# A change to a kernel

A Trainium2 kernel in Tile. Each change is traced through the code before it is run; then its result is given, and at the end why.

## The inputs

From the reference program:

~~~python
D_MODEL = 2048
BATCH = 1
SEQ = 256
DEPTH = 2
NORM_EPS = 1e-6
MIX_WIDTH = D_MODEL
CONV_CH = MIX_WIDTH // 2
CONV_K = 3
GLA_HEADS = 4
GLA_DV = (MIX_WIDTH // 2) // GLA_HEADS
GLA_DK = GLA_DV // 2
GLA_GATE_RANK = 16
GLA_GATE_TEMP = 16.0
GLA_CHUNK = 64
ATTN_HEADS = 16
ATTN_HEAD_DIM = D_MODEL // ATTN_HEADS
DILATED_GROUPS = ((128, 1), (512, 4), (2048, 16))
ATTN_BLOCK = 128
D_FF = 4 * D_MODEL
N_EVEN = (DEPTH + 1) // 2
N_ODD = DEPTH // 2
IN_SIZES = (CONV_CH, CONV_CH, CONV_CH, GLA_HEADS * GLA_DK, GLA_HEADS * GLA_DK,
            GLA_HEADS * GLA_DV, GLA_HEADS * GLA_DV, GLA_GATE_RANK)
IN_OFFSETS = tuple(int(v) for v in np.cumsum(IN_SIZES)[:-1])
IN_COLS = sum(IN_SIZES)
kernel_name = "hybrid_conv_gla_dilated_trunk"
_first_inputs = setup_inputs
_narrow_inputs = setup_inputs
~~~

The reference program's inputs, by name, type and shape:

~~~text
x: float32 [1, 256, 2048]
norm_mix_g: float32 [2, 2048]
norm_mlp_g: float32 [2, 2048]
final_norm_g: float32 [2048]
hyb_w_in: float32 [1, 2048, 6160]
conv_w: float32 [1, 3, 1024]
gla_w_gate2: float32 [1, 16, 512]
gla_b_gate: float32 [1, 512]
gla_norm_g: float32 [1, 256]
hyb_w_out: float32 [1, 2048, 2048]
attn_w_qkv: float32 [1, 2048, 6144]
attn_w_o: float32 [1, 2048, 2048]
mlp_w1: float32 [2, 2048, 8192]
mlp_w2: float32 [2, 8192, 2048]
~~~

## The kernel

This version passes the check below.

~~~python
import math
from collections import deque
from contextlib import ExitStack
import numpy as np
import concourse.bass as bass
import concourse.tile as tile
from concourse import mybir
from concourse._compat import with_exitstack
F32 = mybir.dt.float32
F32R = mybir.dt.float32r
U8 = mybir.dt.uint8
AF = mybir.ActivationFunctionType
OP = mybir.AluOpType
AX = mybir.AxisListType
P = 128
T = 256
D = 2048
NK = D // P
HEADS = 16
DH = 128
GH = 4
DK = 128
DV = 256
CONV = 1024
DFF = 8192
NCHUNK = 4
EPS = 1e-6
C_MIX0, C_MLP0, C_MIX1, C_MLP1, C_FIN = 0, 16, 32, 48, 64
C_CONV = 80
C_GLA = 104
N_VEC = 106
class Group:
    def __init__(self, src, first, n, kind, rhs, evac, korder=None):
        self.src, self.first, self.n, self.kind = src, first, n, kind
        self.rhs, self.evac, self.korder = rhs, evac, korder
        self.ps = {}
@with_exitstack
def trunk_kernel(ctx: ExitStack, tc, xin, vecs, w_in, w_gate, w_gate2, w_out, w_qkv, w_o, w1, w2,
                 cmat, dlmat, masks, out):
    nc = tc.nc
    pe, dve, act = nc.tensor, nc.vector, nc.scalar
    PSUM = bass.MemoryType.PSUM
    const = ctx.enter_context(tc.tile_pool(name="const", bufs=1))
    wts = ctx.enter_context(tc.tile_pool(name="wts", bufs=1))
    tmp = ctx.enter_context(tc.tile_pool(name="tmp", bufs=2))
    psum = ctx.enter_context(tc.tile_pool(name="psum", bufs=8, space=PSUM))
    ctx.enter_context(tc.manual_schedule())
    RAW, WB, LA = 6, 4, 3
    def bank(name):
        return psum.tile([P, 512], F32, tag="ps", name=name)
    vec = const.tile([P, N_VEC], F32, name="vec")
    cm = const.tile([P, 2, P], F32, name="cm")
    ident, cums = cm[:, 0, :], cm[:, 1, :]
    ones = const.tile([P, 1], F32, name="ones")
    x = const.tile([P, NK, T], F32, name="x")
    gpool = tc.alloc_tile_pool(name="gla", bufs=1)
    msk = gpool.tile([P, 8, P], U8, name="msk")
    wg2 = gpool.tile([P, 512], F32, name="wg2")
    ap_ = {}
    def end_gla():
        while bg:
            advance()
        gpool.release()
        ap_["p"] = ctx.enter_context(tc.tile_pool(name="att", bufs=2, reuse_waits="tile"))
        ap_["dl"] = ap_["p"].tile([P, 2, 384], F32, bufs=1, name="dl")
        act.dma_start(ap_["dl"], dlmat)
    act.dma_start(vec, vecs)
    dve.memset(ones, 1.0)
    steps = []
    def add(g):
        for i in range(g.n):
            steps.append((g, i))
    raws, his, los = {}, {}, {}
    def load(s):
        g, i = steps[s]
        raws[s] = wts.tile([P, 1024], F32, tag="raw", bufs=RAW, name=f"raw{s}")
        nc.sync.dma_start(raws[s], g.src[g.first + i])
    def split(s):
        r = raws.pop(s)
        h = his[s] = wts.tile([P, 1024], F32R, tag="wh", bufs=WB, name=f"wh{s}")
        lo = los[s] = wts.tile([P, 1024], F32R, tag="wl", bufs=WB, name=f"wl{s}")
        act.activation(h, r, AF.Copy)
        dve.tensor_tensor(lo, r, h.bitcast(F32), op=OP.subtract)
    def mm(out_, lhsT, rhs, start, stop):
        pe.matmul(out_, lhsT=lhsT, rhs=rhs, start=start, stop=stop, skip_group_check=True)
    def sub_a(g, i, j, wh, wl):
        if j not in g.ps:
            g.ps[j] = bank(f"acc{j}")
        p = g.ps[j]
        for kk in range(2):
            n = 2 * i + kk
            rhs = g.rhs(n)
            c = slice(kk * 512 + j * P, kk * 512 + (j + 1) * P)
            mm(p, wh[:, c], rhs, n == 0, False)
            mm(p[:, T:], wl[:, c], rhs[:, :T], False, n == 15)
    def sub_b(g, i, j, wh, wl):
        tt, kk = divmod(j, 2)
        if tt not in g.ps:
            g.ps[tt] = bank(f"accv{tt}")
        p = g.ps[tt]
        n = 2 * i + kk
        a = g.rhs(n)
        hi, lo = a[:, tt * P:(tt + 1) * P], a[:, T + tt * P:T + (tt + 1) * P]
        c = slice(kk * 512, (kk + 1) * 512)
        mm(p, hi, wh[:, c], n == 0, False)
        mm(p, lo, wh[:, c], False, False)
        mm(p, hi, wl[:, c], False, n == 15)
    def sub_g(g, i, j, wh, wl):
        if 0 not in g.ps:
            g.ps[0] = bank("accg")
        p = g.ps[0]
        for kk in range(2 * j, 2 * j + 2):
            n = 8 * i + kk
            rhs = g.rhs(n)
            c = slice(kk * P, (kk + 1) * P)
            mm(p, wh[:, c], rhs, n == 0, False)
            mm(p[:, T:], wl[:, c], rhs[:, :T], False, n == 15)
    bg = deque()
    def advance():
        if bg:
            gen, every = bg[0]
            if next(gen, 0) == 0:
                bg.popleft()
    def spawn(gen):
        bg.append((gen, 1))
    def zipped(gens, gap):
        gens = list(gens)
        while gens:
            for g_ in list(gens):
                if next(g_, 0) == 0:
                    gens.remove(g_)
                else:
                    yield 1
                for _ in range(gap):
                    yield 1
    xs = {}
    def scale_split(k, col):
        t = const.tile([P, 2 * T], F32R, tag=f"xs{k}", name=f"xs{k}")
        g_ = vec[:, col + k:col + k + 1]
        act.activation(t[:, :T], x[:, k, :], AF.Copy, scale=g_)
        dve.scalar_tensor_tensor(t[:, T:], x[:, k, :], g_, t[:, :T].bitcast(F32),
                                 op0=OP.mult, op1=OP.subtract)
        xs[k] = t
    ssq = {}
    def square_sum(k):
        sq = tmp.tile([P, T], F32, tag="sq", name="sq")
        if k == 0:
            ssq["a"] = const.tile([P, T], F32, tag="ssq", bufs=2, name="ssq")
            act.activation(ssq["a"], x[:, k, :], AF.Square)
        else:
            act.activation(sq, x[:, k, :], AF.Square)
            dve.tensor_tensor(ssq["a"], ssq["a"], sq, op=OP.add)
    R = {}
    def rsqrt_cols(dst, src, scale, n):
        v = tmp.tile([P, 8], F32, tag="rv", name="rv")[:, :n]
        a = tmp.tile([P, 8], F32, tag="ra", name="ra")[:, :n]
        dve.tensor_scalar(v, src, scale, EPS, op0=OP.mult, op1=OP.add)
        act.activation(a, v, AF.Sqrt)
        dve.reciprocal(dst, a)
        dve.tensor_tensor(a, dst, dst, op=OP.mult)
        dve.tensor_tensor(a, a, v, op=OP.mult)
        dve.tensor_scalar(a, a, -0.5, 1.5, op0=OP.mult, op1=OP.add)
        dve.tensor_tensor(dst, dst, a, op=OP.mult)
    def norm_factor():
        a = ssq["a"]
        p = bank("pss")
        for tt in range(2):
            pe.matmul(p[:, tt:tt + 1], lhsT=a[:, tt * P:(tt + 1) * P], rhs=ones,
                      start=True, stop=True)
        yield 1
        c = R["c"] = const.tile([P, 2], F32, tag="rc", bufs=2, name="rc")
        rsqrt_cols(c, p[:, :2], 1.0 / D, 2)
        yield 1
        yield 1
        p = bank("prb")
        for tt in range(2):
            pe.matmul(p[:, tt * P:(tt + 1) * P], lhsT=c[:, tt:tt + 1].to_broadcast([P, P]),
                      rhs=ident, start=True, stop=True)
        yield 1
        b = R["b"] = const.tile([P, T], F32, tag="rb", bufs=2, name="rb")
        act.activation(b, p[:, :T], AF.Copy)
        yield 1
    def total(p, tag="u"):
        t = tmp.tile([P, T], F32, tag="t", bufs=3, name="t")
        act.activation(t, p[:, :T], AF.Copy)
        u = tmp.tile([P, T], F32, tag=tag, bufs=4, name=tag)
        dve.tensor_tensor(u, p[:, T:], t, op=OP.add)
        return u
    def split_into(t, v):
        act.activation(t[:, :T], v, AF.Copy)
        dve.tensor_tensor(t[:, T:], v, t[:, :T].bitcast(F32), op=OP.subtract)
    later = deque()
    def flush():
        while later:
            later.popleft()()
    def residual(k, p, col=None, last=False):
        dve.tensor_tensor(x[:, k, :], x[:, k, :], p[:, :T], op=OP.add)
        dve.tensor_tensor(x[:, k, :], x[:, k, :], p[:, T:], op=OP.add)
        if col is not None:
            def rest():
                if last:
                    xf[k] = const.tile([P, T], F32, tag=f"xs{k}", name=f"xf{k}")
                    act.activation(xf[k], x[:, k, :], AF.Copy,
                                   scale=vec[:, col + k:col + k + 1])
                else:
                    scale_split(k, col)
                square_sum(k)
                if k == NK - 1 and not last:
                    spawn(norm_factor())
            later.append(rest)
    ys = {}
    def y_tile(k):
        ys[k] = const.tile([P, 2 * T], F32R, tag=f"ys{k}", name=f"ys{k}")
        return ys[k]
    gl = {}
    def evac_qk(pair):
        def f(j, p):
            if j == 0:
                gl["q", pair] = gpool.tile([P, 2, T], F32, tag="gq", bufs=2, name="gq")
                gl["k", pair] = gpool.tile([P, 2, T], F32, tag="gk", bufs=2, name="gk")
            u = total(p)
            def rest():
                if j < 2:
                    dve.scalar_tensor_tensor(gl["q", pair][:, j, :], u, DK ** -0.5, R["b"],
                                             op0=OP.mult, op1=OP.mult)
                else:
                    dve.tensor_tensor(gl["k", pair][:, j - 2, :], u, R["b"], op=OP.mult)
                    if j == 3:
                        gl["qk_done", pair] = True
            later.append(rest)
        return f
    def evac_v(store, i):
        def f(tt, p):
            if tt == 0:
                store[i] = (ap_["p"] if ap_ else gpool).tile([P, 2, 512], F32, tag="v", bufs=2, name="v")
            act.activation(store[i][:, tt, :], p, AF.Copy, scale=R["c"][:, tt:tt + 1])
        return f
    def evac_glow(j, p):
        t = total(p)
        ga = gl["ga"] = gpool.tile([32, T], F32, tag="ga", bufs=1, name="ga")
        dve.memset(ga, 1.0)
        dve.tensor_tensor(ga[:16, :], t[:16, :], R["b"][:16, :], op=OP.mult)
        spawn(gates())
    def gates():
        yield 1
        la = gl["la"] = gpool.tile([P, 2, 512], F32, tag="la", bufs=1, name="la")
        for tt in range(2):
            p = bank("pz")
            pe.matmul(p, lhsT=gl["ga"][:17, tt * P:(tt + 1) * P], rhs=wg2[:17, :],
                      start=True, stop=True)
            yield 1
            e = gpool.tile([P, 512], F32, tag="e", name="e")
            act.activation(e, p, AF.Abs)
            act.activation(e, e, AF.Exp, scale=-1.0)
            act.activation(e, e, AF.Ln, bias=1.0)
            dve.scalar_tensor_tensor(la[:, tt, :], p, 0.0, e, op0=OP.min, op1=OP.subtract)
            yield 1
    def gla_pair(pair):
        q, k = gl["q", pair], gl["k", pair]
        la = gl["la"]
        p = bank("pg")
        for h in range(2):
            for tt in range(2):
                c = (2 * pair + h) * P
                pe.matmul(p[:, h * T + tt * P:h * T + (tt + 1) * P], lhsT=la[:, tt, c:c + P],
                          rhs=cums, start=True, stop=True)
        yield 1
        G = gpool.tile([P, 2, T], F32, tag="G", name="G")
        act.activation(G.rearrange("p h t -> p (h t)"), p, AF.Copy)
        yield 1
        AT = gpool.tile([P, 4, P], F32, tag="AT", name="AT")
        dve.memset(AT, 0.0)
        off = gpool.tile([P, 2, P], F32, tag="off", name="off")
        E, W, PS = {}, {}, {}
        def halves(t, b):
            v = t.rearrange("p h (n s b) -> p (h n) s b", s=2, b=b)
            return v[:, :, 0, :], v[:, :, 1, :]
        def expo(lv):
            b = 1 << lv
            e = E[lv] = gpool.tile([P, 2, T], F32, tag="E", bufs=2, name="E")
            if b <= 64:
                g0, g1 = halves(G, b)
                e0, e1 = halves(e, b)
                mid = g0[:, :, b - 1:b].to_broadcast([P, T // b, b])
                dve.tensor_tensor(e0, mid, g0, op=OP.subtract)
                if b < 64:
                    dve.tensor_tensor(e1, g1, mid, op=OP.subtract)
                else:
                    dve.tensor_copy(e1, g1)
            else:
                for h in range(2):
                    g_, e_ = G[:, h, :], e[:, h, :]
                    dve.tensor_scalar(e_[:, 64:128], g_[:, 64:128], -1.0, g_[:, 127:128],
                                      op0=OP.mult, op1=OP.add)
                    dve.tensor_scalar(e_[:, 0:64], g_[:, 0:64], -1.0, g_[:, 63:64],
                                      op0=OP.mult, op1=OP.add)
                    dve.tensor_scalar(e_[:, 0:64], e_[:, 0:64], g_[:, 127:128], None, op0=OP.add)
                    dve.tensor_copy(e_[:, 128:192], g_[:, 128:192])
                    dve.tensor_scalar(e_[:, 192:256], g_[:, 192:256], g_[:, 191:192], None,
                                      op0=OP.add)
            act.activation(e, e, AF.Exp)
        def weigh(lv):
            b = 1 << lv
            w = W[lv] = gpool.tile([P, 2, T], F32, tag="W", bufs=2, name="W")
            e = E.pop(lv)
            for s, src in ((0, k), (1, q)):
                dve.tensor_tensor(halves(w, b)[s], halves(e, b)[s], halves(src, b)[s], op=OP.mult)
        def score(lv):
            p = PS[lv] = bank("psc")
            for h in range(2):
                if lv == 7:
                    w = W[lv]
                    pe.matmul(p[:, h * P:(h + 1) * P], lhsT=w[:, h, :P], rhs=w[:, h, P:],
                              start=True, stop=True)
                else:
                    for tt in range(2):
                        c = slice(tt * P, (tt + 1) * P)
                        l, r = (k, q) if lv < 0 else (W[lv], W[lv])
                        pe.matmul(p[:, (2 * h + tt) * P:(2 * h + tt + 1) * P], lhsT=l[:, h, c],
                                  rhs=r[:, h, c], start=True, stop=True)
        def merge(lv):
            p = PS.pop(lv)
            W.pop(lv, None)
            if lv == 7:
                act.activation(off.rearrange("p h t -> p (h t)"), p[:, :T], AF.Copy)
            else:
                m = msk[:, lv + 1, :].unsqueeze(1).to_broadcast([P, 4, P])
                dve.copy_predicated(AT, m, p.rearrange("p (b t) -> p b t", b=4))
        for st in range(-1, 11):
            if 0 <= st < 8:
                expo(st)
            if 0 <= st - 1 < 8:
                weigh(st - 1)
                yield 1
            if -1 <= st - 2 < 8:
                score(st - 2)
                yield 1
            if st == 1:
                pass
            if -1 <= st - 3 < 8:
                merge(st - 3)
                yield 1
        yield 1
        v = gl["v"][pair]
        for h in range(2):
            po = bank("po")
            for dvt in range(2):
                c = slice(h * DV + dvt * P, h * DV + (dvt + 1) * P)
                o_ = po[:, dvt * T:(dvt + 1) * T]
                mm(o_[:, :P], v[:, 0, c], AT[:, 2 * h, :], True, True)
                mm(o_[:, P:], v[:, 0, c], off[:, h, :], True, False)
                mm(o_[:, P:], v[:, 1, c], AT[:, 2 * h + 1, :], False, True)
                yield 1
            sq = gpool.tile([P, 2, T], F32, tag="E", bufs=2, name="osq")
            act.activation(sq.rearrange("p d t -> p (d t)"), po, AF.Square)
            yield 1
            yield 1
            pss = bank("pos")
            for tt in range(2):
                for dvt in range(2):
                    mm(pss[:, tt:tt + 1], sq[:, dvt, tt * P:(tt + 1) * P], ones, dvt == 0,
                       dvt == 1)
            yield 1
            rc = tmp.tile([P, 2], F32, tag="orc", name="orc")
            rsqrt_cols(rc, pss[:, :2], 1.0 / DV, 2)
            yield 1
            yield 1
            prb = bank("porb")
            for tt in range(2):
                pe.matmul(prb[:, tt * P:(tt + 1) * P], lhsT=rc[:, tt:tt + 1].to_broadcast([P, P]),
                          rhs=ident, start=True, stop=True)
            yield 1
            rb = gpool.tile([P, T], F32, tag="orb", bufs=1, name="orb")
            act.activation(rb, prb[:, :T], AF.Copy)
            y = gpool.tile([P, 2, T], F32, tag="W", bufs=2, name="oy")
            dve.tensor_tensor(y, po.rearrange("p (d t) -> p d t", d=2),
                              rb.unsqueeze(1).to_broadcast([P, 2, T]), op=OP.mult)
            for dvt in range(2):
                n = (2 * pair + h) * 2 + dvt
                dve.tensor_tensor(y[:, dvt, :], y[:, dvt, :], gl["r", n], op=OP.mult)
                split_into(y_tile(8 + n), y[:, dvt, :])
                yield 1
    def evac_r(half):
        def f(j, p):
            u = total(p)
            n = 4 * half + j
            def rest():
                r = gl["r", n] = gpool.tile([P, T], F32, tag=f"r{n}", bufs=1, name=f"r{n}")
                dve.tensor_tensor(u, u, R["b"], op=OP.mult)
                act.activation(r, u, AF.Silu)
                act.activation(r, r, AF.Copy, scale=vec[:, C_GLA + n % 2:C_GLA + n % 2 + 1])
            later.append(rest)
        return f
    cv = {}
    def evac_conv(which, half):
        def f(j, p):
            n = 4 * half + j
            if which == "c":
                t = tmp.tile([P, T], F32, tag="t", bufs=3, name="t")
                act.activation(t, p[:, :T], AF.Copy)
                u = cv[n] = gpool.tile([P, T], F32, tag=f"cc{j}", bufs=1, name=f"cc{j}")
                dve.tensor_tensor(u, p[:, T:], t, op=OP.add)
                return
            u = total(p)
            def rest_x():
                dve.tensor_tensor(u, u, cv[n], op=OP.mult)
                dve.tensor_tensor(u, u, R["b2"], op=OP.mult)
                y = cv[n]
                w = [vec[:, C_CONV + i * 8 + n:C_CONV + i * 8 + n + 1] for i in range(3)]
                dve.tensor_scalar(y, u, w[2], None, op0=OP.mult)
                for s in (1, 2):
                    dve.scalar_tensor_tensor(y[:, s:], u[:, :T - s], w[2 - s], y[:, s:],
                                             op0=OP.mult, op1=OP.add)
            def rest_b():
                dve.tensor_tensor(u, u, R["b"], op=OP.mult)
                dve.tensor_tensor(u, u, cv[n], op=OP.mult)
                split_into(y_tile(n), u)
            later.append(rest_x if which == "x" else rest_b)
        return f
    at = {}
    def evac_aqk(pair):
        def f(j, p):
            if j == 0:
                at["q", pair] = ap_["p"].tile([P, 2, T], F32, tag="gq", name="aq")
                at["k", pair] = ap_["p"].tile([P, 2, T], F32, tag="gk", name="ak")
            u = total(p)
            def rest():
                dst = at["q" if j < 2 else "k", pair][:, j % 2, :]
                dve.tensor_tensor(dst, u, R["b"], op=OP.mult)
                if j == 3:
                    spawn(zipped([head(2 * pair), head(2 * pair + 1)], 1))
            later.append(rest)
        return f
    def head(h):
        q, k = at["q", h // 2][:, h % 2, :], at["k", h // 2][:, h % 2, :]
        v = at["v"][h // 4]
        vc = slice((h % 4) * DH, (h % 4 + 1) * DH)
        slope = 2.0 ** (-8.0 * (h + 1) / HEADS)
        bias = ap_["p"].tile([P, 384], F32, tag="bias", name="bias")
        dve.scalar_tensor_tensor(bias, ap_["dl"][:, 0, :], slope, ap_["dl"][:, 1, :], op0=OP.mult, op1=OP.add)
        ps = bank("pqk")
        pe.matmul(ps[:, :P], lhsT=q[:, :P], rhs=k[:, :P], start=True, stop=True)
        pe.matmul(ps[:, P:384], lhsT=q[:, P:], rhs=k, start=True, stop=True)
        yield 1
        st = ap_["p"].tile([P, 3, P], F32, tag="st", name="st")
        sf = st.rearrange("p b t -> p (b t)")
        dve.scalar_tensor_tensor(sf, ps[:, :384], DH ** -0.5, bias, op0=OP.mult, op1=OP.add)
        nm = ap_["p"].tile([P, 3], F32, tag="nm", name="nm")
        dve.tensor_reduce(nm, st, axis=AX.X, op=OP.max, negate=True)
        dve.tensor_tensor(nm[:, 1:2], nm[:, 1:2], nm[:, 2:3], op=OP.min)
        z = ap_["p"].tile([P, 2], F32, tag="z", name="z")
        act.activation(sf[:, :P], sf[:, :P], AF.Exp, bias=nm[:, 0:1], accum_out=z[:, 0:1])
        act.activation(sf[:, P:], sf[:, P:], AF.Exp, bias=nm[:, 1:2], accum_out=z[:, 1:2])
        yield 1
        dve.reciprocal(z, z)
        dve.tensor_scalar(sf[:, :P], sf[:, :P], z[:, 0:1], None, op0=OP.mult)
        dve.tensor_scalar(sf[:, P:], sf[:, P:], z[:, 1:2], None, op0=OP.mult)
        yield 1
        pt = bank("ppt")
        for b in range(3):
            pe.transpose(pt[:, b * P:(b + 1) * P], st[:, b, :], ident)
        yield 1
        pT = ap_["p"].tile([P, 384], F32, tag="pT", name="pT")
        act.activation(pT, pt[:, :384], AF.Copy)
        yield 1
        po = bank("pao")
        mm(po[:, :T], v[:, 0, vc], pT[:, :T], True, False)
        mm(po[:, P:T], v[:, 1, vc], pT[:, T:], False, True)
        yield 1
        y = y_tile(h)
        split_into(y, po[:, :T])
        yield 1
    hs = {}
    def evac_h(i):
        def f(j, p):
            u = total(p)
            n = 4 * i + j
            def rest():
                dve.tensor_tensor(u, u, R["b"], op=OP.mult)
                dve.scalar_tensor_tensor(u, u, 0.0, u, op0=OP.max, op1=OP.mult)
                hs[n] = const.tile([P, 2 * T], F32R, tag=f"ys{n}", name=f"hs{n}")
                split_into(hs[n], u)
            later.append(rest)
        return f
    xf = {}
    def add_mlp(layer, col, last=False):
        per = DFF // NCHUNK // 512
        for c in range(NCHUNK):
            for i in range(per):
                g = (layer * NCHUNK + c) * per + i
                add(Group(w1, g * 8, 8, "a", lambda n: xs[n], evac_h(i)))
            for i in range(4):
                g = (layer * NCHUNK + c) * 4 + i
                fin = c == NCHUNK - 1
                add(Group(w2, g * 8, 8, "a", lambda n: hs[n],
                          lambda j, p, i=i, fin=fin: residual(
                              4 * i + j, p, col if fin else None, last and fin)))
    YORDER = [0, 1, 2, 3, 8, 9, 10, 11, 12, 13, 14, 15, 4, 5, 6, 7]
    gl["v"], at["v"] = {}, {}
    X = lambda n: xs[n]
    triggers = {}
    add(Group(w_in, 0, 8, "a", X, evac_r(0)))
    add(Group(w_in, 8, 8, "a", X, evac_r(1)))
    add(Group(w_gate, 0, 2, "g", X, evac_glow))
    for pair in range(2):
        add(Group(w_in, 16 + 16 * pair, 8, "a", X, evac_qk(pair)))
        add(Group(w_in, 24 + 16 * pair, 8, "b", X, evac_v(gl["v"], pair)))
        triggers[len(steps)] = lambda pair=pair: spawn(zipped([gla_pair(pair)], 1))
    for half in range(2):
        for i, which in enumerate("cxb"):
            add(Group(w_in, 48 + 8 * (3 * half + i), 8, "a", X, evac_conv(which, half)))
    for i in range(4):
        add(Group(w_out, 8 * i, 8, "a", lambda n: ys[YORDER[n]],
                  lambda j, p, i=i: residual(4 * i + j, p, C_MLP0)))
    triggers[len(steps)] = end_gla
    add_mlp(0, C_MIX1)
    for quad in range(4):
        add(Group(w_qkv, 24 * quad, 8, "b", X, evac_v(at["v"], quad)))
        for s in range(2):
            add(Group(w_qkv, 24 * quad + 8 + 8 * s, 8, "a", X, evac_aqk(2 * quad + s)))
    for i in range(4):
        add(Group(w_o, 8 * i, 8, "a", lambda n: ys[n],
                  lambda j, p, i=i: residual(4 * i + j, p, C_MLP1)))
    add_mlp(1, C_FIN, last=True)
    for i in range(8):
        nc.sync.dma_start(x[:, 2 * i:2 * i + 2, :], xin[:, 2 * i:2 * i + 2, :])
        if i < RAW:
            load(i)
    act.dma_start(cm, cmat)
    act.dma_start(wg2[:17, :], w_gate2)
    for i in range(2):
        m = gpool.tile([P, 2, T], F32, tag="E", bufs=2, name="mload")
        mf = m.rearrange("p h t -> p (h t)")
        act.dma_start(mf, masks[:, 512 * i:512 * (i + 1)])
        dve.tensor_copy(msk[:, 4 * i:4 * i + 4, :].rearrange("p m t -> p (m t)"), mf)
    for s in range(LA):
        for k in (2 * s, 2 * s + 1):
            scale_split(k, C_MIX0)
        split(s)
        load(s + RAW)
    for k in range(2 * LA, NK):
        scale_split(k, C_MIX0)
    for k in range(NK):
        square_sum(k)
    def first_norm():
        yield from norm_factor()
        b2 = R["b2"] = const.tile([P, T], F32, name="rb2")
        dve.tensor_tensor(b2, R["b"], R["b"], op=OP.mult)
        yield 1
    spawn(first_norm())
    SUB = {"a": (sub_a, 4), "b": (sub_b, 4), "g": (sub_g, 4)}
    for s, (g, i) in enumerate(steps):
        if s in triggers:
            flush()
            triggers[s]()
        if s + LA < len(steps):
            split(s + LA)
        if s + LA + RAW < len(steps):
            load(s + LA + RAW)
        f, n = SUB[g.kind]
        wh, wl = his.pop(s), los.pop(s)
        for j in range(n):
            f(g, i, j, wh, wl)
            flush()
            if i == g.n - 1:
                if g.kind == "a":
                    g.evac(j, g.ps.pop(j))
                elif g.kind == "b" and j % 2 == 1:
                    g.evac(j // 2, g.ps.pop(j // 2))
                elif g.kind == "g" and j == n - 1:
                    g.evac(0, g.ps.pop(0))
            advance()
    flush()
    while bg:
        advance()
    for _ in norm_factor():
        pass
    for k in range(NK):
        eng = nc.gpsimd if k % 4 == 3 else dve
        eng.tensor_tensor(xf[k], xf[k], R["b"], op=OP.mult)
        nc.sync.dma_start(out[:, k, :], xf[k])
def _blocks(w):
    n = w.shape[1] // 512
    return np.ascontiguousarray(
        w.reshape(8, 2, P, n, 512).transpose(3, 0, 2, 1, 4)).reshape(n * 8, P, 1024)
def _constants():
    i = np.arange(P)
    cm = np.zeros((P, 2, P), np.float32)
    cm[:, 0] = np.eye(P)
    cm[:, 1] = ((i[:, None] <= i[None, :]) & (i[:, None] // 64 == i[None, :] // 64)) / 16.0
    dl = np.zeros((P, 2, 3, P), np.float32)
    for b, (q0, k0) in enumerate(((0, 0), (P, 0), (P, P))):
        d = (q0 + i)[:, None] - (k0 + i)[None, :]
        n = (d >= 0) * ((d <= 128) * 1 + (d % 4 == 0) * 1 + (d % 16 == 0) * 1)
        dl[:, 0, b] = np.where(n > 0, -d, 0)
        dl[:, 1, b] = np.where(n > 0, np.log(np.maximum(n, 1)), -1e30)
    m = np.zeros((P, 8, P), np.float32)
    m[:, 0] = np.eye(P)
    for lv in range(7):
        b = 1 << lv
        same = i[:, None] // (2 * b) == i[None, :] // (2 * b)
        m[:, lv + 1] = same & ((i[:, None] // b) % 2 == 0) & ((i[None, :] // b) % 2 == 1)
    return cm, dl.reshape(P, 2, 384), m.reshape(P, 1024)
def _layout(x, norm_mix_g, norm_mlp_g, final_norm_g, hyb_w_in, conv_w, gla_w_gate2, gla_b_gate,
            gla_norm_g, hyb_w_out, attn_w_qkv, attn_w_o, mlp_w1, mlp_w2):
    f = lambda a: np.asarray(a)
    col = lambda v: f(v).reshape(-1, P).T
    a = {}
    a["xin"] = np.ascontiguousarray(f(x)[0].T.reshape(NK, P, T).transpose(1, 0, 2))
    a["vecs"] = np.ascontiguousarray(np.concatenate(
        [col(norm_mix_g[0]), col(norm_mlp_g[0]), col(norm_mix_g[1]), col(norm_mlp_g[1]),
         col(final_norm_g), col(conv_w[0][0]), col(conv_w[0][1]), col(conv_w[0][2]),
         col(gla_norm_g[0])], axis=1))
    w = f(hyb_w_in[0])
    ab, ac, ax, q, k, v, r, g = np.split(w, np.cumsum([1024] * 3 + [512] * 2 + [1024] * 2), axis=1)
    parts = [r]
    for pr in range(2):
        c = slice(pr * 256, pr * 256 + 256)
        parts += [q[:, c], k[:, c], v[:, pr * 512:pr * 512 + 512]]
    for h in range(2):
        c = slice(h * 512, h * 512 + 512)
        parts += [ac[:, c], ax[:, c], ab[:, c]]
    a["w_in"] = _blocks(np.concatenate(parts, axis=1))
    gp = np.zeros((2, P, 8, P), np.float32)
    gp[..., :16] = g.reshape(2, 8, P, 16).transpose(0, 2, 1, 3)
    a["w_gate"] = gp.reshape(2, P, 1024)
    a["w_gate2"] = np.concatenate([f(gla_w_gate2[0]), f(gla_b_gate[0])[None]], axis=0)
    wo = f(hyb_w_out[0]).reshape(NK, P, D)
    a["w_out"] = _blocks(wo[[0, 1, 2, 3, 8, 9, 10, 11, 12, 13, 14, 15, 4, 5, 6, 7]].reshape(D, D))
    w = f(attn_w_qkv[0])
    parts = []
    for quad in range(4):
        parts.append(w[:, 4096 + quad * 512:4096 + quad * 512 + 512])
        for s in range(2):
            c = quad * 512 + s * 256
            parts += [w[:, c:c + 256], w[:, 2048 + c:2048 + c + 256]]
    a["w_qkv"] = _blocks(np.concatenate(parts, axis=1))
    a["w_o"] = _blocks(f(attn_w_o[0]))
    a["w1"] = np.concatenate([_blocks(f(mlp_w1[l])) for l in range(2)])
    a["w2"] = np.concatenate([_blocks(f(mlp_w2[l]).reshape(NCHUNK, D, D)[c])
                              for l in range(2) for c in range(NCHUNK)])
    a["cmat"], a["dlmat"], a["masks"] = _constants()
    return a
_ORDER = ["xin", "vecs", "w_in", "w_gate", "w_gate2", "w_out", "w_qkv", "w_o", "w1", "w2",
          "cmat", "dlmat", "masks"]
def kernel(**inputs):
    import concourse.bacc as bacc
    from concourse.bass_utils import run_bass_kernel_spmd
    nc = bacc.Bacc("TRN2", target_bir_lowering=False, num_devices=1)
    arrays = {n: np.ascontiguousarray(v) for n, v in _layout(**inputs).items()}
    aps = {n: nc.dram_tensor(n, arrays[n].shape, mybir.dt.from_np(arrays[n].dtype),
                             kind="ExternalInput").ap() for n in _ORDER}
    out = nc.dram_tensor("out_dram", (P, NK, T), F32, kind="ExternalOutput").ap()
    with tile.TileContext(nc) as tc:
        trunk_kernel(tc, **aps, out=out)
    r = run_bass_kernel_spmd(nc, [arrays], core_ids=[0])
    o = r.results[0]["out_dram"]
    return np.ascontiguousarray(o.transpose(2, 1, 0)).reshape(1, T, D)
~~~

## The check

Each version is built for the chip and then run in the instruction-level simulator with its race detector on. The run must end, and the outputs must be finite and agree with the reference within bounds. A version can fail by a data race, a semaphore race, a deadlock, NaN or inf, wrong values, a read of memory that it has not written, or a refusal by the build. The simulator fills memory that was never written with NaN and refuses most reads of bytes that still belong to an earlier tile. Tile gives a tile its slot at its first write; tiles of one tag take their slots in the order in which the code first writes them, while other ready work may be reordered; a deadlock over slots is found when the kernel is built.

## Change 1, to the kernel above

~~~diff
--- before.py
+++ after.py
@@ -45,7 +45,7 @@
     tmp = ctx.enter_context(tc.tile_pool(name="tmp", bufs=2))
     psum = ctx.enter_context(tc.tile_pool(name="psum", bufs=8, space=PSUM))
     ctx.enter_context(tc.manual_schedule())
-    RAW, WB, LA = 6, 4, 3
+    RAW, WB, LA = 4, 5, 4
     def bank(name):
         return psum.tile([P, 512], F32, tag="ps", name=name)
     vec = const.tile([P, N_VEC], F32, name="vec")
@@ -115,24 +115,20 @@
             c = slice(kk * P, (kk + 1) * P)
             mm(p, wh[:, c], rhs, n == 0, False)
             mm(p[:, T:], wl[:, c], rhs[:, :T], False, n == 15)
-    bg = deque()
+    bg = []
+    clock = [0]
     def advance():
-        if bg:
-            gen, every = bg[0]
-            if next(gen, 0) == 0:
-                bg.popleft()
-    def spawn(gen):
-        bg.append((gen, 1))
-    def zipped(gens, gap):
-        gens = list(gens)
-        while gens:
-            for g_ in list(gens):
-                if next(g_, 0) == 0:
-                    gens.remove(g_)
+        clock[0] += 1
+        for item in bg:
+            if item[1] <= clock[0]:
+                wait = next(item[0], None)
+                if wait is None:
+                    bg.remove(item)
                 else:
-                    yield 1
-                for _ in range(gap):
-                    yield 1
+                    item[1] = clock[0] + wait
+                return
+    def spawn(gen, after=1):
+        bg.append([gen, clock[0] + after])
     xs = {}
     def scale_split(k, col):
         t = const.tile([P, 2 * T], F32R, tag=f"xs{k}", name=f"xs{k}")
@@ -170,8 +166,7 @@
         yield 1
         c = R["c"] = const.tile([P, 2], F32, tag="rc", bufs=2, name="rc")
         rsqrt_cols(c, p[:, :2], 1.0 / D, 2)
-        yield 1
-        yield 1
+        yield 7
         p = bank("prb")
         for tt in range(2):
             pe.matmul(p[:, tt * P:(tt + 1) * P], lhsT=c[:, tt:tt + 1].to_broadcast([P, P]),
@@ -199,14 +194,17 @@
         if col is not None:
             def rest():
                 if last:
-                    xf[k] = const.tile([P, T], F32, tag=f"xs{k}", name=f"xf{k}")
-                    act.activation(xf[k], x[:, k, :], AF.Copy,
+                    if k == 0:
+                        fp = ctx.enter_context(
+                            tc.tile_pool(name="fin", bufs=1, reuse_waits="tile"))
+                        xf["x"] = fp.tile([P, NK, T], F32, name="xf")
+                    act.activation(xf["x"][:, k, :], x[:, k, :], AF.Copy,
                                    scale=vec[:, col + k:col + k + 1])
                 else:
                     scale_split(k, col)
                 square_sum(k)
                 if k == NK - 1 and not last:
-                    spawn(norm_factor())
+                    spawn(norm_factor(), 15)
             later.append(rest)
     ys = {}
     def y_tile(k):
@@ -240,15 +238,14 @@
         ga = gl["ga"] = gpool.tile([32, T], F32, tag="ga", bufs=1, name="ga")
         dve.memset(ga, 1.0)
         dve.tensor_tensor(ga[:16, :], t[:16, :], R["b"][:16, :], op=OP.mult)
-        spawn(gates())
+        spawn(gates(), 4)
     def gates():
-        yield 1
         la = gl["la"] = gpool.tile([P, 2, 512], F32, tag="la", bufs=1, name="la")
         for tt in range(2):
             p = bank("pz")
             pe.matmul(p, lhsT=gl["ga"][:17, tt * P:(tt + 1) * P], rhs=wg2[:17, :],
                       start=True, stop=True)
-            yield 1
+            yield 2
             e = gpool.tile([P, 512], F32, tag="e", name="e")
             act.activation(e, p, AF.Abs)
             act.activation(e, e, AF.Exp, scale=-1.0)
@@ -264,10 +261,10 @@
                 c = (2 * pair + h) * P
                 pe.matmul(p[:, h * T + tt * P:h * T + (tt + 1) * P], lhsT=la[:, tt, c:c + P],
                           rhs=cums, start=True, stop=True)
-        yield 1
+        yield 2
         G = gpool.tile([P, 2, T], F32, tag="G", name="G")
         act.activation(G.rearrange("p h t -> p (h t)"), p, AF.Copy)
-        yield 1
+        yield 2
         AT = gpool.tile([P, 4, P], F32, tag="AT", name="AT")
         dve.memset(AT, 0.0)
         off = gpool.tile([P, 2, P], F32, tag="off", name="off")
@@ -329,18 +326,17 @@
         for st in range(-1, 11):
             if 0 <= st < 8:
                 expo(st)
+            yield 1
+            if -1 <= st - 2 < 8:
+                score(st - 2)
+            yield 1
             if 0 <= st - 1 < 8:
                 weigh(st - 1)
-                yield 1
+            yield 2
             if -1 <= st - 2 < 8:
-                score(st - 2)
-                yield 1
-            if st == 1:
-                pass
-            if -1 <= st - 3 < 8:
-                merge(st - 3)
-                yield 1
-        yield 1
+                merge(st - 2)
+            yield 1
+        yield 3
         v = gl["v"][pair]
         for h in range(2):
             po = bank("po")
@@ -353,8 +349,7 @@
                 yield 1
             sq = gpool.tile([P, 2, T], F32, tag="E", bufs=2, name="osq")
             act.activation(sq.rearrange("p d t -> p (d t)"), po, AF.Square)
-            yield 1
-            yield 1
+            yield 4
             pss = bank("pos")
             for tt in range(2):
                 for dvt in range(2):
@@ -363,13 +358,12 @@
             yield 1
             rc = tmp.tile([P, 2], F32, tag="orc", name="orc")
             rsqrt_cols(rc, pss[:, :2], 1.0 / DV, 2)
-            yield 1
-            yield 1
+            yield 8
             prb = bank("porb")
             for tt in range(2):
                 pe.matmul(prb[:, tt * P:(tt + 1) * P], lhsT=rc[:, tt:tt + 1].to_broadcast([P, P]),
                           rhs=ident, start=True, stop=True)
-            yield 1
+            yield 2
             rb = gpool.tile([P, T], F32, tag="orb", bufs=1, name="orb")
             act.activation(rb, prb[:, :T], AF.Copy)
             y = gpool.tile([P, 2, T], F32, tag="W", bufs=2, name="oy")
@@ -428,7 +422,7 @@
                 dst = at["q" if j < 2 else "k", pair][:, j % 2, :]
                 dve.tensor_tensor(dst, u, R["b"], op=OP.mult)
                 if j == 3:
-                    spawn(zipped([head(2 * pair), head(2 * pair + 1)], 1))
+                    (spawn(head(2 * pair), 4), spawn(head(2 * pair + 1), 5))
             later.append(rest)
         return f
     def head(h):
@@ -451,18 +445,18 @@
         z = ap_["p"].tile([P, 2], F32, tag="z", name="z")
         act.activation(sf[:, :P], sf[:, :P], AF.Exp, bias=nm[:, 0:1], accum_out=z[:, 0:1])
         act.activation(sf[:, P:], sf[:, P:], AF.Exp, bias=nm[:, 1:2], accum_out=z[:, 1:2])
-        yield 1
+        yield 2
         dve.reciprocal(z, z)
         dve.tensor_scalar(sf[:, :P], sf[:, :P], z[:, 0:1], None, op0=OP.mult)
         dve.tensor_scalar(sf[:, P:], sf[:, P:], z[:, 1:2], None, op0=OP.mult)
-        yield 1
+        yield 5
         pt = bank("ppt")
         for b in range(3):
             pe.transpose(pt[:, b * P:(b + 1) * P], st[:, b, :], ident)
         yield 1
         pT = ap_["p"].tile([P, 384], F32, tag="pT", name="pT")
         act.activation(pT, pt[:, :384], AF.Copy)
-        yield 1
+        yield 3
         po = bank("pao")
         mm(po[:, :T], v[:, 0, vc], pT[:, :T], True, False)
         mm(po[:, P:T], v[:, 1, vc], pT[:, T:], False, True)
@@ -505,7 +499,7 @@
     for pair in range(2):
         add(Group(w_in, 16 + 16 * pair, 8, "a", X, evac_qk(pair)))
         add(Group(w_in, 24 + 16 * pair, 8, "b", X, evac_v(gl["v"], pair)))
-        triggers[len(steps)] = lambda pair=pair: spawn(zipped([gla_pair(pair)], 1))
+        triggers[len(steps)] = lambda pair=pair: spawn(gla_pair(pair), 6)
     for half in range(2):
         for i, which in enumerate("cxb"):
             add(Group(w_in, 48 + 8 * (3 * half + i), 8, "a", X, evac_conv(which, half)))
@@ -547,7 +541,7 @@
         b2 = R["b2"] = const.tile([P, T], F32, name="rb2")
         dve.tensor_tensor(b2, R["b"], R["b"], op=OP.mult)
         yield 1
-    spawn(first_norm())
+    spawn(first_norm(), 15)
     SUB = {"a": (sub_a, 4), "b": (sub_b, 4), "g": (sub_g, 4)}
     for s, (g, i) in enumerate(steps):
         if s in triggers:
@@ -575,10 +569,15 @@
         advance()
     for _ in norm_factor():
         pass
-    for k in range(NK):
-        eng = nc.gpsimd if k % 4 == 3 else dve
-        eng.tensor_tensor(xf[k], xf[k], R["b"], op=OP.mult)
-        nc.sync.dma_start(out[:, k, :], xf[k])
+    xf = xf["x"]
+    for i in (3, 0, 1, 2):
+        c = slice(4 * i, 4 * i + 4)
+        eng = nc.gpsimd if i == 3 else dve
+        eng.tensor_tensor(xf[:, c, :], xf[:, c, :],
+                          R["b"].unsqueeze(1).to_broadcast([P, 4, T]), op=OP.mult)
+    for i in range(4):
+        c = slice(4 * i, 4 * i + 4)
+        nc.sync.dma_start(out[:, c, :], xf[:, c, :])
 def _blocks(w):
     n = w.shape[1] // 512
     return np.ascontiguousarray(
~~~

### Trace

**Step 1. Hunks in order.**
- `RAW, WB, LA = 4, 5, 4`: slots of tags `raw`, `wh`, `wl`, and the prefetch distance.
- `bg`, `clock`, `advance`, `spawn`: background generators go from a serial deque to a list of timed items. `zipped` is gone.
- `norm_factor`: `yield 7`.
- `residual`: final tiles move from tags `xs{k}` to one tile in a new pool `fin`, and `norm_factor` is spawned with 15.
- `gates`, `gla_pair`: new waits, and score, weigh and merge in a new order inside the level loop.
- `evac_aqk`, `head`: two timed spawns and new waits.
- Triggers: `spawn(gla_pair(pair), 6)`. `first_norm` is spawned with 15.
- Tail: four products of [P, 4, T], then four stores.

**Step 2. Weight ring.** The preload issues `load` 0..3. The startup loop runs s = 0..3 with `split(s)` then `load(s + 4)`, so raws 0..7 are issued, each reuse after its reader. Main trip s = 0 does `split(4)`, `load(8)`, and raw 8 takes the slot that split 4 has just read. A middle trip s = 100 holds wh 100..104, five tiles in five slots, and the tile displaced is 99, whose matmuls are already in the code. The guards `s + LA < len(steps)` stop the last trips. Bytes before: 6·4096 + 8·4096 = 57344. After: 4·4096 + 10·4096 = 57344. The ring holds.

**Step 3. Space for `fin`.** The new tile is 16·256·4 = 16384 bytes. `att` holds dl 3072, v 8192, gq and gk 8192, bias 3072, st 3072, pT 3072, about 28.8 KB in all. Together that is about 45.2 KB, in the region where `gla` had 53248 bytes before its release. The passing code fitted the larger figure, so space raises nothing.

**Step 4. The scheduler.** `advance` adds 1 to `clock[0]`, serves the first item that is due, and returns. Removal happens just before `return`, so the loop over `bg` is not disturbed. `while bg: advance()` keeps counting, so it ends. The difference that matters: a later item runs whenever the earlier one is waiting. Formerly `bg[0]` had to finish before the second generator began. Can the two `gla_pair` generators now overlap?

**Step 5. Length of pair 0.** Let tick 0 be the clock at its trigger. The first call comes at 6 (`pg`). `yield 2` gives 8 (G written), and the next `yield 2` gives 10 (`AT` memset, then st = -1). Each trip of `for st in range(-1, 11)` waits 1 + 1 + 2 + 1 = 5, unconditionally. Twelve trips take 60 ticks, so the loop ends at 70. `yield 3` gives 73. Each head then costs 1 + 1 + 4 + 1 + 8 + 2 + 1 + 1 = 19. Head 0 reads `AT` at 73 and 74, and head 1 reads `AT[:, 2 * h, :]` at 92 and 93. The generator ends at 111. Nothing stands ahead of it: `gates` lasts about 10 ticks and was spawned before the pair 0 q/k group began.

**Step 6. Start of pair 1.** Between the triggers lie the pair 1 q/k group and v group, 8 steps each with 4 substeps, hence 64 advances. Pair 1 is due at 64 + 6 = 70. Pair 0 is served at 70, so pair 1 emits `pg` at 71 and is due again at 73. Pair 0 takes 73, 74 and 75 (the last one emits `osq` and waits 4). At 76 pair 1 writes G. The last reader of pair 0's G is `expo(7)` at 10 + 40 = 50, so G is free. Pair 1 is due again at 78, pair 0 not until 79. At tick 78 pair 1 therefore runs:
`AT = gpool.tile([P, 4, P], F32, tag="AT", name="AT")`
`dve.memset(AT, 0.0)`

**Step 7. How many slots has `AT`?** The line gives no `bufs`, and `gpool = tc.alloc_tile_pool(name="gla", bufs=1)`, so there is one. Pair 0's `AT` still has readers at ticks 92 and 93:
`mm(o_[:, :P], v[:, 0, c], AT[:, 2 * h, :], True, True)` with h = 1, and its companion on `2 * h + 1`.
The memset needs the slot at its first write, and the slot is freed only after those reads.

**Step 8. Can the reads get ahead of the memset?** The kernel enters `tc.manual_schedule()`, so the written order is the order of issue. The Trainium skill's TensorE and PSUM pages give VectorE a strict FIFO queue and say that MATMULs start and complete in program order.
- VectorE stands at pair 1's `AT` memset (tick 78) until PE has done pair 0's head 1 `po` matmuls (92, 93).
- PE reaches those only after `prb` of head 0 (tick 88), whose lhsT is `rc`.
- `rc` is produced by `rsqrt_cols(rc, pss[:, :2], 1.0 / DV, 2)` at tick 80, VectorE work behind the memset.

A second path closes as well. The steps from tick 80 on use `wl` tiles whose `dve.tensor_tensor(lo, ...)` also falls behind the memset once the prefetch of four steps is used up: the tile split at tick 80 is consumed at tick 96, which is after 92, so this path adds nothing before head 1. That corrects the claim of a second path; only the `rc` path is firm, and it is enough.

**Step 9. A shift of a tick or two.** The gap between the memset at 78 and the last read at 93 is 15 ticks. A different tie between the items moves pair 1 by at most a few ticks, so the overlap does not depend on an off-by-one.

**Step 10. Reordered levels.** At trip st, `score(st - 2)` reads the W made by `weigh(st - 2)` in the trip before, and `merge(st - 2)` follows in the same trip. Trip st = 1 scores level -1 from q and k. W has two slots: when level st-1 is written, level st-2 has just been scored. E: `expo(st)` is written while level st-1 still waits for its weigh, which makes two. Inside one generator this is consistent.

**Step 11. Norm timing.** `first_norm` runs at 15, 16 and 23, and `R["b"]` exists at 24, before the first evacuation at substep 28. The same count serves the later norms. The one after `w_out` is drained by `end_gla`.

**Step 12. Heads.** One takes about 2 + 5 + 1 + 3 + 1 + 1 = 13 ticks after its start, and a new pair comes every 32 or more. The last pair is spawned as `w_o` begins, and its first step reads ys[0] and ys[1]. ys[14] and ys[15] are read only at step 7, from tick 28, by when both heads have ended.

**Step 13. Tail.** `R["b"].unsqueeze(1).to_broadcast([P, 4, T])` matches [P, 4, T]. All operands are in SBUF, so GpSimd can access them. `xf` is rebound only after `flush()` has run every closure.

**Step 14. Weighing.** The one fault is the single `AT` slot: pair 1 claims it at tick 78 while pair 0 needs it until 93, with VectorE and PE waiting on each other through `rc`. It depends on the fixed emission order, not on run-time timing, so it should appear on every build as a slot deadlock. No data race should be met first, since the slot allocator forces the wait. The forecast is a deadlock found before any output exists.

Verdict before the run: it deadlocks (chance of passing: 4 in 100).

### Result

The version deadlocked.

~~~text
DeadlockException: Deadlock detected!
Tile AT_1663 (needed by I-1664, InstMemset from kernel.py::269) is waiting for a slot of tag 'AT' (without tag= or offset=, a tile's tag is its name) of pool 'gla' (bufs=1); all of that tag's slots are held by AT_1155.
Tile raw62_1693 (needed by I-1694, InstDMACopy from kernel.py::77) is waiting for a slot of tag 'raw' of pool 'wts' (bufs=4); all of that tag's slots are held by raw58_1567, raw59_1593, raw60_1620, raw61_1653.
If the tiles on a line above must be live at the same time, raise bufs= for their tag or give some of them another tag.
  line 653, in kernel: with tile.TileContext(nc) as tc:
~~~

## Trying a fix

Steps 6 to 8 found it: I-1664 is pair 1's `AT` memset, and AT_1155 is pair 0's tile in the one slot. The stalled raw62 follows VectorE's splits. Overlap also crowds `E`, `W`; a later pair 1 spawn cures all.

~~~diff
--- before.py
+++ after.py
@@ -500,5 +500,5 @@
         add(Group(w_in, 16 + 16 * pair, 8, "a", X, evac_qk(pair)))
         add(Group(w_in, 24 + 16 * pair, 8, "b", X, evac_v(gl["v"], pair)))
-        triggers[len(steps)] = lambda pair=pair: spawn(gla_pair(pair), 6)
+        triggers[len(steps)] = lambda pair=pair: spawn(gla_pair(pair), 6 + 44 * pair)
     for half in range(2):
         for i, which in enumerate("cxb"):
~~~

Pair 0 still starts at tick 6 and ends at 111. Pair 1, triggered at 64, now starts at 114, so no `gpool` slot is shared by live generators. It ends at 219, before `w_out` starts at 256 and needs its `ys` tiles. No bytes are added. Left over is a hidden fault in the `fin` pool or the head timing, though ring and bank counts look sound. Chance of passing: 88 in 100.

The patched version passed the check.

The pass confirms that a later start of pair 1 removes the deadlock; the patched version was not run on a chip. The patch cures the fault by placing pair 1's `AT` memset after pair 0's last read. It gives up all overlap of the two pairs, more than the `AT` slot alone asks for. The 44 is a fixed count: altered waits in `gla_pair` or another group order need a recount. Crowding of `E` and `W` was not tested alone.

## Why change 1 failed

By the given slot rule and the message, a tile waits at its first write while all of its tag's slots are held; here pair 1's `AT` waits until the readers of pair 0's `AT`, in the one slot, have released it. Under `tc.manual_schedule()` that wait holds whatever VectorE has queued behind it, so it deadlocks when those readers need such work. In the first kernel `bg[0]` had to finish before the next generator began, so pair 0's reads were written before pair 1's memset.

On a chip. The build stops while the instructions are being ordered, so no program exists and nothing reaches a chip.

The trace in hindsight. Steps 5 to 8 decided it, and their counts hold on recount: the memset at tick 78, the last reads at 92 and 93, one `AT` slot and the loop through `rc`. Step 12 is loose: its sum "2 + 5 + 1 + 3 + 1 + 1 = 13 ticks" leaves out the first `yield 1` of `head` and counts the last one. The waits add up to 14, with the last work at 13, which changes nothing, as a pair comes every 32 or more. Step 9 measures only the overlap; the loop through `rc` also needs the memset to be written before the tick 80 work, a margin of two ticks, so step 9 does not show that the deadlock itself would survive a shift of a few ticks. In step 8 the sentence "A second path closes as well." is false, as that step itself goes on to find: a tile split at tick 80 is not consumed before tick 96. The patched version keeps the ring, level order, `fin` pool and tail, so its pass settles steps 2, 3, 10 and 13 for this check.

To carry over. When a serial queue of background generators becomes one that interleaves them, go through every tag that both write, counting its slots. For each write that finds them all held, compare its tick with that of the last read of the tile whose slot it takes. If the read is written later, see whether it depends on work queued behind the write.
